# A change to a kernel

A Trainium2 kernel in Tile. Each change is traced through the code before it is run; then its result is given, and at the end why.

## The inputs

From the reference program:

~~~python
D_MODEL = 1024
BATCH = 1
SEQ = 256
DEPTH = 2
N_A_LAYERS = DEPTH // 2
N_B_LAYERS = DEPTH - N_A_LAYERS
MLSTM_HEADS = 4
MLSTM_INNER = 2 * D_MODEL
MLSTM_HEAD_DIM = MLSTM_INNER // MLSTM_HEADS
CONV_WIDTH = 4
MLSTM_CHUNK = 128
ATTN_HEADS = 16
ATTN_HEAD_DIM = D_MODEL // ATTN_HEADS
MOBA_BLOCK = 256
MOBA_TOPK = 3
MOBA_QCHUNK = 32
N_EXPERTS = 16
N_GROUPS = 4
EXPERTS_PER_GROUP = N_EXPERTS // N_GROUPS
MOE_TOPK = 2
D_FF_EXPERT = 512
MOE_ROW_BLOCK = 256
DEEPNORM_ALPHA = (2.0 * DEPTH) ** 0.25
DEEPNORM_BETA = (8.0 * DEPTH) ** -0.25
LN_EPS = 1e-5
N_MOD_PER_LAYER = 6
kernel_name = 'hybrid_mlstm_moba_groupmoe'
~~~

The reference program's inputs, by name, type and shape:

~~~text
x: float32 [1, 256, 1024]
c: float32 [1, 1024]
w_ada: float32 [1024, 14336]
b_ada: float32 [14336]
ln_g: float32 [2, 2, 1024]
ln_b: float32 [2, 2, 1024]
a_w_in: float32 [1, 1024, 4096]
a_conv_w: float32 [1, 4, 2048]
a_conv_b: float32 [1, 2048]
a_wq: float32 [1, 4, 512, 512]
a_wk: float32 [1, 4, 512, 512]
a_wv: float32 [1, 4, 512, 512]
a_w_if: float32 [1, 2048, 8]
a_b_if: float32 [1, 8]
a_gn_g: float32 [1, 2048]
a_skip: float32 [1, 2048]
a_w_out: float32 [1, 2048, 1024]
b_w_kv: float32 [1024, 2048]
b_wq: float32 [1, 1024, 1024]
b_wo: float32 [1, 1024, 1024]
moe_w_router: float32 [1024, 16]
moe_b_router: float32 [16]
moe_w_gate: float32 [2, 16, 1024, 512]
moe_w_up: float32 [2, 16, 1024, 512]
moe_w_down: float32 [2, 16, 512, 1024]
~~~

## The kernel

This version passes the check below. Parts that the changes do not touch are left out, as marked.

~~~python
from collections import deque
from contextlib import ExitStack
import numpy as np
import concourse.bass as bass
import concourse.tile as tile
from concourse import mybir
F32 = mybir.dt.float32
F32R = mybir.dt.float32r
BF16 = mybir.dt.bfloat16
I32 = mybir.dt.int32
AF = mybir.ActivationFunctionType
OP = mybir.AluOpType
AX = mybir.AxisListType
PSUM = bass.MemoryType.PSUM
P = 128
D = 1024
S = 256
NT = S // P
KD = D // P
DI = 2048
KI = DI // P
NH = 4
DH = DI // NH
AH = 16
E = 16
NG = 4
SLOTS = 64
ALPHA = (2.0 * 2) ** 0.25
EPS = 1e-5
RING = 10
RING2 = 11
EXTRA = 4
RATE = (0.9, 1.3, 0.9)
ON_PE = (2, 4, 12, 6)
WA = 3
WB = 3
AHEAD = 100
FIRST = 300
QZ = 3
LO_TAGS = ("yh", "yl", "aT", "shared")
SMALL = 1
LATE = 2
WARM = 5, 4
PIN = True
S0 = 1
GROUPS = 3
START = dict(p=(1, "P"), P=(0, "P"), v=(1, "V"), V=(0, "V"))
LOW = (), (2,), (2,), (2,)
SEQ = "dddvVd1xsd0dss", "dddvVd1xsd0dss", "dddvVd1xsd0dss"
FILL = 8, 4, 14
LEAD = 1, 4
PE_ORDER = 1, 0, 4, 3, 2
LAST = (0, 256), (256, 256), (512, 256), (768, 256)
PAST = 4
AT = 2, 6
BACC = dict(dynamic_dma_scratch_size=1024)
BIG = 1e30
def _columns(groups):
    at, span, o = {}, [], 0
    for g, names in enumerate(groups):
        o0 = o
        for n, w in names:
            at[n] = (g, o - o0, w)
            o += w
        span.append((o0, o - o0))
    return at, span, o
PC, PC_SPAN, NPC = _columns(((("c", KD), ("bada", 112), ("lng", 32), ("lnb", 32), ("wr", KD * E), ("br", E)),
                             (("cb", KI), ("gn", KI), ("skip", KI), ("cw", 4 * KI), ("wif", KI * 8), ("bif", 2))))
CS, CS_SPAN, NCS = _columns(((("ident", P), ("sel4", 1), ("iota", SLOTS), ("selr", E)),
                             (("hide", S), ("before", P), ("self", 12)), (("dist", 384),)))
def constants():
    a = np.zeros((P, NCS), np.float32)
    p = np.arange(P)[:, None]
    f = np.arange(P)[None, :]
    def put(name, v):
        g, o, w = CS[name]
        o += CS_SPAN[g][0]
        a[:, o:o + w] = v
    put("ident", np.eye(P))
    tri = np.where(p <= f, 0.0, BIG)
    put("hide", np.concatenate([tri, np.zeros((P, P))], 1))
    dd = (p - f).astype(np.float64)
    put("dist", np.concatenate([np.where(dd >= 0, dd, BIG), dd + P, np.where(dd >= 0, dd, BIG)], 1))
    put("before", (p < f))
    put("iota", np.arange(SLOTS)[None, :])
    put("sel4", p % 32 == 0)
    m = np.zeros((P, 12))
    for g in range(4):
        for j in range(4):
            m[32 * g + j, j] = 1
            m[32 * g + 4 + j, 4 + j] = 1
    put("self", m)
    m = np.zeros((P, E))
    for g in range(4):
        for j in range(E):
            m[32 * g + j, j] = 1
    put("selr", m)
    return a
class Ordered:
    pinned = False
    def __init__(self, tc, engine):
        self.tc, self.engine = tc, engine
    def __getattr__(self, name):
        f = getattr(self.engine, name)
        if not Ordered.pinned:
            return f
        def g(*a, **kw):
            return self.tc.keep_in_program_order(f(*a, **kw))
        return g
class Blocks:
    def __init__(self, parts):
        self.parts = parts
    def __getitem__(self, key):
        p, k, n = key
        size = self.parts[0].shape[1]
        i, j = (k, k + 1) if isinstance(k, int) else (k.start, k.stop)
        assert (j - 1) // size == i // size
        return self.parts[i // size][p, i % size if isinstance(k, int) else slice(i % size, (j - 1) % size + 1), n]
def body(tc, **aps):
    with ExitStack() as ctx:
        _body(ctx, tc, **aps)
def _body(ctx, tc, x, w_ada, a_w_in, a_wq, a_wk, a_wv, a_w_out, b_w_kv, b_wq, b_wo, moe_w_gate, moe_w_up,
          moe_w_down, pc, rows, cst, out):
    nc = tc.nc
    V, A, T = [Ordered(tc, e) for e in (nc.vector, nc.scalar, nc.tensor)]
    G = nc.gpsimd
    keep = ctx.enter_context(tc.tile_pool(name="keep", bufs=1))
    small = ctx.enter_context(tc.tile_pool(name="small", bufs=2))
    ring = ctx.enter_context(tc.tile_pool(name="ring", bufs=RING * 2))
    psA = ctx.enter_context(tc.tile_pool(name="psA", bufs=4, space=PSUM))
    psB = ctx.enter_context(tc.tile_pool(name="psB", bufs=4, space=PSUM))
    def bankA(name):
        return psA.tile([P, 512], F32, tag="A", name=name)
    def bankB(name):
        return psB.tile([P, 512], F32, tag="B", name=name)
    cs = {0: keep.tile([P, CS_SPAN[0][1]], F32, name="cs")}
    pk = {0: keep.tile([P, PC_SPAN[0][1]], F32, name="pk")}
    xt = keep.tile([P, NT, D], F32, name="xt")
    rw = keep.tile([P, P], F32, name="rw")
    G.memset(rw, 0.0)
    nc.sync.dma_start(pk[0][:, 0:KD], pc[:, 0:KD])
    def load_x(q):
        nc.sync.dma_start(xt[:, :, 256 * q:256 * q + 256], x[:, 256 * q:256 * q + 256].rearrange("(t p) d -> p t d", p=P))
    def C(name):
        g, o, w = CS[name]
        return cs[g][:, o:o + w]
    def K(name):
        g, o, w = PC[name]
        return pk[g][:, o:o + w]
    def load_group(pool, tiles, spans, src, g, queue=A):
        o, w = spans[g]
        tiles[g] = pool.tile([P, w], F32, name=f"group{len(tiles)}_{w}")
        queue.dma_start(tiles[g], src[:, o:o + w])
    ident = C("ident")
    more, plan = deque(), deque()
    work = []
    count = [0]
    def pieces(name, *srcs):
        count[0] += 1
        srcs = [src.rearrange("(k p) n -> p k n", p=P) for src in srcs]
        _, k, n = srcs[0].shape
        m = min(1024 // n, k)
        parts = [[] for _ in srcs]
        for i in range(k // m):
            for z, src in enumerate(srcs):
                pool = ring
                if plan and plan[0]:
                    pool = more[0]
                    more.rotate(-1)
                plan.rotate(-1)
                parts[z].append(pool.tile([P, m, n], F32, tag="w", name=f"{name}_{z}{i}"))
                nc.sync.dma_start(parts[z][i], src[:, m * i:m * i + m, :])
        return [Blocks(v) for v in parts]
    def piece(name, src):
        return pieces(name, src)[0]
    def more_rings(stack, n, name, side=None, lead=0):
        new = [stack.enter_context(tc.tile_pool(name=f"{name}{i}", bufs=1, side=side, reuse_waits="tile")) for i in range(n)]
        more.extendleft(new if side is None else new[::-1])
        make_plan(lead)
        def end():
            for p in new:
                more.remove(p)
            make_plan(0)
        stack.callback(end)
    def make_plan(lead):
        plan.clear()
        if more:
            n, m = 2 * RING + len(more) - lead, len(more)
            plan.extend([0] * lead + [(i + 1) * m // n - i * m // n for i in range(n)])
    def room(name, n):
        return [ring.tile([P, 1024], F32, tag="w", name=f"{name}{i}") for i in range(n)]
    def cols(w, j, name):
        v = [piece(f"{name}_{i}", w[512 * i:512 * i + 512, 512 * j:512 * j + 512]) for i in range(2)]
        return lambda k: v[k // 4][:, k % 4:k % 4 + 2, :]
    def split(pool, src, name, dst=None, low=None):
        if dst is None:
            dst = pool.tile([P, 2, 2, 512], F32R, tag="whl", name=name)
        with tc.high_priority(AHEAD):
            A.copy(dst[:, 0], src)
            (low or V).tensor_tensor(dst[:, 1], src, dst[:, 0].bitcast(F32), op=OP.subtract)
        return [(dst[:, 0, i, :], dst[:, 1, i, :]) for i in range(2)]
    def split_to(hi, lo, src):
        A.copy(hi, src)
        V.tensor_tensor(lo, src, hi.bitcast(F32), op=OP.subtract)
    def mm3(ps, l, r, start, stop):
        T.matmul(ps, l[0], r[0], start=start, stop=False, skip_group_check=True)
        T.matmul(ps, l[0], r[1], start=False, stop=False, skip_group_check=True)
        T.matmul(ps, l[1], r[0], start=False, stop=stop, skip_group_check=True)
    def block_cm(banks, w, act, start, stop):
        for c in range(4):
            o = banks[c // 2][:, 256 * (c % 2):256 * (c % 2) + 256]
            mm3(o, tuple(v[:, P * c:P * c + P] for v in w), act, start and c % 2 == 0, stop)
    def dense_cm(pool, w, ks, act, banks, name, part=None):
        for i in range(0, len(ks), 2):
            if part is not None and i not in part:
                continue
            pump()
            ws = split(pool, w(ks[i]), f"{name}{ks[i]}")
            for z in range(2):
                if z:
                    pump()
                block_cm(banks, ws[z], act(i + z), i + z == 0, i + z == len(ks) - 1)
    def dense_tm(pool, w, ks, act, banks, name):
        for i in range(0, len(ks), 2):
            pump()
            ws = split(pool, w(ks[i]), f"{name}{ks[i]}")
            for z in range(2):
                if z:
                    pump()
                for t in range(NT):
                    mm3(banks[t], act(i + z, t), ws[z], i + z == 0, i + z == len(ks) - 1)
    mod = keep.tile([P, 14, KD], F32, name="mod")
    coef = keep.tile([P, 8, KD], F32, name="coef")
    csil = K("c")
    epsc = keep.tile([P, 1], F32, name="epsc")
    warm = keep.tile([P, 1], F32, name="warm")
    wr = keep.tile([P, KD * E + E], F32, name="wr")
    rb = keep.tile([P, 2 * E], F32, name="rb")
    G.memset(wr, 0.0)
    ones = keep.tile([P, 1], F32, name="ones")
# ... lines 241 to 244 left out
    gaterow = {}
    before = keep.tile([P, P], BF16, name="before")
    onesq = keep.tile([P, 1], BF16, name="onesq")
    G.memset(onesq, 1.0)
    def stay_warm(n, name):
        if n:
            ps = bankB(f"warm{name}")
        for _ in range(n):
            tc.keep_in_program_order(T.matmul(ps, onesq.to_broadcast([P, P]), onesq.to_broadcast([P, 512]), start=True, stop=True))
    def shared(name):
        return keep.tile([P, 512], F32, tag="shared", name=name)
    def is_gate(j):
        return j < 12 and j % 3 == 2
    def ada_load(j, hf, i):
        return piece(f"ada{j}_{hf}_{i}", w_ada[512 * i:512 * i + 512, D * j + 512 * hf:D * j + 512 * hf + 512])
    def ada_sum(j, hf, red, accs):
# ... lines 261 to 269 left out
        if not is_gate(j):
            mr = small.tile([P, 256], F32, tag="cv", name=f"mr{j}_{hf}")
# ... lines 272 to 281 left out
    def ada_columns(j, hf, mr):
        pt = bankB(f"adat{j}_{hf}")
        q = slice(64 * hf, 64 * hf + 64)
        for b in range(2):
            T.transpose(pt[:, 64 * b:64 * b + 64], mr[q, P * b:P * b + P], ident[q, q])
        k = 4 * hf
        V.tensor_tensor(mod[:, j, k:k + 4].rearrange("p (g b) -> p b g", b=2),
                        pt[:, 0:P].rearrange("p (b g z) -> p b g z", b=2, g=2)[:, :, :, 0],
                        K("bada")[:, 8 * j + k:8 * j + k + 4].rearrange("p (g b) -> p b g", b=2), op=OP.add)
    def ada_end(j, hf, red, accs, delay):
        mr = ada_sum(j, hf, red, accs)
        for _ in range(delay):
            yield 0
        if not is_gate(j):
            ada_columns(j, hf, mr)
    def ada_steps(j, hf, nacc=1, delay=8):
        acc = [work[0].tile([P, 512], F32, tag="adacc", name=f"adacc{j}_{hf}_{i}") for i in range(nacc)]
# ... lines 299 to 309 left out
        for _ in range(delay):
            yield 0
        yield from ada_end(j, hf, ones.to_broadcast([P, 32]), acc, delay // 4)
    def ada_pe(j, hf, delay=2):
        ps = bankB(f"adapp{j}_{hf}")
        for i in range(2):
            w = ada_load(j, hf, i)
            for k in range(4):
                T.matmul(ps[32 * k:32 * k + 32, :], csil[:, 4 * i + k:4 * i + k + 1].to_broadcast([P, 32]), w[:, k, :],
                         start=(i == 0), stop=(i == 1))
        pr = work[0].tile([P, 512], F32, tag="adacc", name=f"adapr{j}_{hf}")
        A.copy(pr, ps)
        yield 8
        for _ in range(delay):
            yield 0
        yield from ada_end(j, hf, C("sel4").to_broadcast([P, 32]), [pr], delay)
    def run_all(g):
        for _ in g:
            pass
# ... lines 329 to 331 left out
    def step(g):
        try:
            return next(g)
        except StopIteration:
            return None
    def pump():
        for p in list(tail):
            if step(p[1]) is None:
                tail.remove(p)
        rate[1] = min(rate[1] + rate[0], 4.0)
        while todo and rate[1] >= 1:
            r = step(todo[0][1])
            if r:
                rate[1] -= r
            else:
                tail.append(todo.popleft())
    def ada_all(js=range(14)):
        for q in (tail, todo):
            for p in [p for p in q if p[0] in js]:
                run_all(p[1])
                q.remove(p)
    def queue(js, r):
        rate[0] = r
        todo.extend((j, (ada_pe if j in ON_PE else ada_steps)(j, hf)) for j in js for hf in range(2))
    def gate_rows(j):
        gt = keep.tile([P, D], F32, tag="gate", name=f"gate{j}")
        for h in range(2):
            pg = bankB(f"adag{j}_{h}")
            for g in range(2):
                q = 2 * h + g
                T.matmul(pg[:, 256 * g:256 * g + 256], ident[:, 32 * q:32 * q + 1].to_broadcast([P, P]), gaterow[j],
                         start=True, stop=True)
            A.activation(gt[:, 512 * h:512 * h + 512], pg, AF.Identity, bias=ones)
        return gt
    def coefs(i, ln, jsh, ks=slice(0, KD)):
        sc = coef[:, 2 * i, :]
        sh = coef[:, 2 * i + 1, :]
        V.tensor_scalar(sc[:, ks], mod[:, jsh + 1, ks], 1.0, None, op0=OP.add)
        if ln is None:
            V.tensor_copy(sh[:, ks], mod[:, jsh, ks])
        else:
            V.tensor_tensor(sh, sc, K("lnb")[:, 8 * ln:8 * ln + 8], op=OP.mult)
            V.tensor_tensor(sh, sh, mod[:, jsh, :], op=OP.add)
            V.tensor_tensor(sc, sc, K("lng")[:, 8 * ln:8 * ln + 8], op=OP.mult)
        return sc, sh
    def before_moe(layer):
# ... lines 378 to 382 left out
        t = small.tile([P, 2, KD, E], F32, tag="cv", name=f"wrt{layer}")
        for z, m in enumerate((sc, sh)):
            V.tensor_tensor(t[:, z], wk, m.unsqueeze(2).to_broadcast([P, KD, E]), op=OP.mult)
        ps = bankB(f"rb{layer}")
        T.matmul(ps[:, 0:2 * KD * E], ones.to_broadcast([P, P]), t.rearrange("p z k e -> p (z k e)"), start=True, stop=True)
        V.tensor_reduce(rb.rearrange("p (z e) -> p z e", z=2), ps[:, 0:2 * KD * E].rearrange("p (z k e) -> p z e k", z=2, k=KD),
                        axis=AX.X, op=OP.add)
        V.scalar_tensor_tensor(wr[:, 0:KD * E].rearrange("p (k e) -> p k e", e=E), rb[:, 0:E].unsqueeze(1).to_broadcast([P, KD, E]),
                               -1.0 / D, t[:, 0], op0=OP.mult, op1=OP.add)
        return gate
    def ln_rows(ln, t, scale):
        for q in range(2):
            for h in range(2):
                A.activation(t[q][:, 512 * h:512 * h + 512], ln_bank(ln, q, h, bankB), AF.Copy, scale=scale)
        return t
    def ln_bank(ln, q, h, bank):
        pg = bank(f"lnps{ln}_{q}_{h}")
        for z in range(4):
            r = 32 * q + 8 * ln + 4 * h + z
            T.matmul(pg[:, P * z:P * z + P], ident[:, r:r + 1].to_broadcast([P, P]), rw, start=True, stop=True)
        return pg
    def transposed(src, name, k2):
        pt = bankB(f"{name}{k2}")
        for kk in range(2):
            k = 2 * k2 + kk
            for t in range(NT):
                T.transpose(pt[:, 256 * kk + P * t:256 * kk + P * t + P], src[:, t, P * k:P * k + P], ident)
        return pt
    def modulated(src, emit, name):
        for k2 in range(KD // 2):
            pt = transposed(src, name, k2)
            for kk in range(2):
                emit(2 * k2 + kk, pt[:, 256 * kk:256 * kk + 256], k2 % 2)
    def affine(dst, ps, sc, sh, k, odd):
        if odd:
            V.tensor_scalar(dst, ps, sc[:, k:k + 1], sh[:, k:k + 1], op0=OP.mult, op1=OP.add)
        else:
            A.activation(dst, ps, AF.Identity, bias=sh[:, k:k + 1], scale=sc[:, k:k + 1])
    def affine_split(hi, lo, sc, sh, nm):
        def emit(k, ps, odd):
            t = small.tile([P, S], F32, tag="cv", name=f"{nm}{k}")
            affine(t, ps, sc, sh, k, odd)
            split_to(hi[:, k, :], lo[:, k, :], t)
        return emit
    def preload(func):
        ins = A.activation(warm, epsc, func)
        tc.keep_in_program_order(ins)
        return ins.ins
    def rstd_of(dst, var):
        A.activation(dst, var, AF.Sqrt, bias=epsc)
        V.reciprocal(dst, dst)
    def add_gated(t, o, n, y, gate, name, dst=xt):
        c = slice(o, o + n)
        tmp = small.tile([P, 512], F32, tag="lntmp", name=f"lntmp{name}{t}{o}")[:, 0:n]
        V.tensor_tensor(tmp, y, gate[:, c], op=OP.mult)
        V.tensor_tensor(dst[:, t, c], dst[:, t, c], tmp, op=OP.add)
    def ln_stats(src, t, name):
        st = small.tile([P, 4, 6], F32, tag="lnst", name=f"lnst{name}{t}")
        mv = small.tile([P, 2], F32, tag="lnmv", name=f"lnmv{name}{t}")
        rs = small.tile([P, 1], F32, tag="lnrs", name=f"lnrs{name}{t}")
        for i in range(4):
            V.bn_stats(st[:, i, :], src[:, t, 256 * i:256 * i + 256])
        V.bn_aggr(mv, st)
        rstd_of(rs, mv[:, 1:2])
        return mv[:, 0:1], rs
    def normalise(src, t, st, on_act=False):
        if on_act:
            nb = small.tile([P, 1], F32, tag="lnnb", name=f"lnnb{count[0]}_{t}")
            V.scalar_tensor_tensor(nb, st[0], -1.0, st[1], op0=OP.mult, op1=OP.mult)
            return A.activation(xt[:, t, :], src[:, t, :], AF.Identity, bias=nb, scale=st[1])
        return V.tensor_scalar(xt[:, t, :], src[:, t, :], st[0], st[1], op0=OP.subtract, op1=OP.mult)
    def ln_affine(row):
        for t in range(NT):
            G.tensor_tensor(xt[:, t, :], xt[:, t, :], row[0], op=OP.mult)
            G.tensor_tensor(xt[:, t, :], xt[:, t, :], row[1], op=OP.add)
    actx = ExitStack()
    wsp = actx.enter_context(tc.tile_pool(name="wsp", bufs=WA))
    work.append(actx.enter_context(tc.tile_pool(name="worka", bufs=2)))
    pa = actx.enter_context(tc.tile_pool(name="pa", bufs=1))
    pe = actx.enter_context(tc.tile_pool(name="pe", bufs=1))
    ph = pe.tile([P, KD, S], F32R, tag="hh", name="hh")
    xc, vall = {}, {}
    for n in PE_ORDER:
        if n == 4:
            pl_ = pe.tile([P, KD, S], F32R, name="hl")
        else:
            xc[n] = pe.tile([P, 4, S], F32, tag=f"xc{n}", name=f"xc{n}")
            vall[n] = pe.tile([P, NT, DH], F32, tag=f"v{n}", name=f"v{n}")
    ptx = ExitStack()
    pt1 = ptx.enter_context(tc.tile_pool(name="pt", bufs=1, side="right"))
    sT = pe.tile([P, NH, 384], F32, name="sT")
    wif = pe.tile([P, KI, 32], F32, name="wif")
    G.memset(wif, 0.0)
# ... lines 476 to 480 left out
    def start_ada_load(q):
        for m in (1, 0):
            wada[m, q] = piece(f"ada{m}_{q}", w_ada[:, D * m + 256 * q:D * m + 256 * q + 256])
            if m and q == 0:
                nc.sync.dma_start(cs[0][:, 0:P + 1], cst[:, 0:P + 1])
                load_x(0)
                nc.sync.dma_start(pk[0][:, KD:], pc[:, KD:PC_SPAN[0][1]])
            elif m:
                load_x(q)
    def start_sum(q, m, eng):
        w = wada[m, q]
        if eng == "P":
            ps = bankB(f"adas{m}_{q}")
            acc = [work[0].tile([P, 256], F32, tag="adacc", name=f"adacs{m}_{q}")]
            for k in range(KD):
                g = 32 * (k % 4)
                T.matmul(ps[g:g + 32, 0:256], csil[:, k:k + 1].to_broadcast([P, 32]), w[:, k, :],
                         start=(k < 4), stop=(k >= 4), skip_group_check=True)
                if q == 0 and k % 4 == 3:
                    stay_warm(FILL[1], f"{m}{k}")
            with tc.high_priority(FIRST):
                A.copy(acc[0], ps[:, 0:256])
        else:
            two = work[0].tile([P, 2, 256], F32, tag="adacc", name=f"adacs{m}_{q}")
            acc = [two[:, 0], two[:, 1]]
            with tc.high_priority(FIRST):
                for k in range(KD):
# ... lines 508 to 510 left out
                    else:
                        V.scalar_tensor_tensor(a, w[:, k, :], c, a, op0=OP.mult, op1=OP.add)
        sums[m, q] = acc, C("sel4") if eng == "P" else ones
    def start_mod(q, m):
        acc, red = sums[m, q]
        pt = bankB(f"adat{m}_{q}")
        with tc.high_priority(FIRST):
            for b in range(2):
                for i, a in enumerate(acc):
                    T.matmul(pt[:, b:b + 1], a[:, P * b:P * b + P], red, start=(i == 0), stop=(i == len(acc) - 1))
            k = slice(2 * q, 2 * q + 2)
            if m:
                V.scalar_tensor_tensor(sc[:, k], pt[:, 0:2], 1.0, K("bada")[:, KD + 2 * q:KD + 2 * q + 2], op0=OP.add, op1=OP.add)
            else:
                V.tensor_tensor(sh[:, k], pt[:, 0:2], K("bada")[:, k], op=OP.add)
    def start_x(q):
        x_ = small.tile([P, 2, S], F32, tag="lntmp", name=f"xT0_{q}")
        A.copy(x_, transposed(xt, "tx", q).rearrange("p (k s) -> p k s", k=2))
        return x_
    def start_emit(q, x_):
        with tc.high_priority(FIRST):
            t = [small.tile([P, S], F32, tag="cv", name=f"aff0_{q}_{kk}") for kk in range(2)]
            for kk in range(2):
                k = 2 * q + kk
                affine(ph[:, k, :], x_[:, kk, :], sc, sh, k, 0)
                affine(t[kk], x_[:, kk, :], sc, sh, k, 1)
            for kk in range(2):
                k = 2 * q + kk
                V.tensor_tensor(pl_[:, k, :], t[kk], ph[:, k, :].bitcast(F32), op=OP.subtract)
    def start_split(q):
        h = sum(z == q for z, _ in halves)
        halves[q, h] = split(wsp, win[h, 2 * q], f"win{h}_{2 * q}", low=G if h in LOW[q] else None)
    def start_loads(q):
        for h in range(3):
            win[h, 2 * q] = piece(f"win{h}_{q}", a_w_in[256 * q:256 * q + 256, 512 * h:512 * h + 512])[:, 0:2, :]
        if q == GROUPS:
            load_group(pa, pk, PC_SPAN, pc, 1, nc.sync)
            G.tensor_copy(wif[:, :, 0:8], K("wif").rearrange("p (k j) -> p k j", j=8))
            nc.sync.dma_start(cs[0][:, P + 1:], cst[:, P + 1:CS_SPAN[0][1]])
            load_group(pa, cs, CS_SPAN, cst, 1, nc.sync)
            nc.sync.dma_start(rw[0:96, :], rows)
            G.tensor_copy(before, C("before"))
    def start_dense(q, hs=range(3)):
        for h in hs:
            ws = halves[q, h] if (q, h) in halves else split(wsp, win[h, 2 * q], f"win{h}_{2 * q}")
            for z in range(2):
                k = 2 * q + z
                block_cm(banks[h], ws[z], hact(k), k == 0, k == KD - 1)
                yield
# ... lines 560 to 572 left out
    for _ in range(3 - S0):
# ... lines 574 to 592 left out
        for _ in dense:
# ... lines 594 to 597 left out
    def xm_part(h, banks=None):
# ... lines 599 to 601 left out
        xm = pt1.tile([P, 4, 3 + S], F32, tag="xm", name=f"xm{h}")
# ... lines 603 to 605 left out
        mh = pt1.tile([P, 4, S], F32R, tag="mh", name=f"mh{h}")
        ml = pt1.tile([P, 4, S], F32R, tag="ml", name=f"ml{h}")
        split_to(mh, ml, xm[:, :, 3:3 + S])
        cw = K("cw").rearrange("p (j k) -> p j k", j=4)
        cv = pa.tile([P, 4, S], F32, tag="q", name=f"cv{h}")
        for j in range(4):
            for c in range(4):
                n = 4 * h + c
                if j == 0:
                    A.activation(cv[:, c, :], xm[:, c, 0:S], AF.Identity, bias=K("cb")[:, n:n + 1], scale=cw[:, 0, n:n + 1])
                else:
                    V.scalar_tensor_tensor(cv[:, c, :], xm[:, c, j:j + S], cw[:, j, n:n + 1], cv[:, c, :], op0=OP.mult, op1=OP.add)
        A.activation(xc[h], cv, AF.Silu)
        ch = pa.tile([P, 4, S], F32R, tag="ch", name=f"ch{h}")
        cl = pt1.tile([P, 4, S], F32R, tag="cl", name=f"cl{h}")
        split_to(ch, cl, xc[h])
        return mh, ml, ch, cl
    def qkv_part(h, parts):
        mh, ml, ch, cl = parts
        wv, wq, wk = [(lambda v: lambda k: v[:, k:k + 2, :])(piece(f"w{n}{h}", w[h])) for n, w in (("v", a_wv), ("q", a_wq), ("k", a_wk))]
        banks = [bankA(f"v{h}_{t}") for t in range(NT)]
# ... lines 627 to 629 left out
        qT = pa.tile([P, 4, S], F32, tag="q", name=f"qT{h}")
        kT = pa.tile([P, 4, S], F32, tag="k", name=f"kT{h}")
# ... lines 632 to 643 left out
    def gates_part():
        pif = bankB("pif")
        for i in range(4):
            for g in range(4):
                T.matmul(pif[32 * g:32 * g + 32, 0:S], wif[:, 4 * i + g, :], xc[i][:, g, :], start=(i == 0), stop=(i == 3))
        sif = pa.tile([P, S], F32, name="sif")
        V.tensor_copy(sif, pif[:, 0:S])
        pg2 = bankB("pgates")
        T.matmul(pg2[0:NH, 0:S], C("self")[:, 0:4], sif, start=True, stop=True)
        T.matmul(pg2[0:NH, S:2 * S], C("self")[:, 4:8], sif, start=True, stop=True)
        r1 = [small.tile([NH, 2, S], F32, tag="lntmp", name=f"grow{i}") for i in range(2)]
        gi, gf, ge, gu = [r1[i // 2][:, i % 2, :] for i in range(4)]
        gl, gd = [small.tile([NH, S], F32, tag="cv", name=f"growa{i}") for i in range(2)]
        gb, gz = gd, sif[0:NH, :]
        gg, gm = ge, gu
        V.tensor_scalar(gi, pg2[0:NH, 0:S], K("bif")[0:NH, 0:1], None, op0=OP.add)
        V.tensor_scalar(gf, pg2[0:NH, S:2 * S], K("bif")[0:NH, 1:2], None, op0=OP.add)
        V.scalar_tensor_tensor(ge, gf, -1.0, gf, op0=OP.mult, op1=OP.min)
        A.activation(ge, ge, AF.Exp)
        V.tensor_scalar(gu, ge, 1.0, None, op0=OP.add)
        A.activation(gl, gu, AF.Ln)
        V.tensor_scalar(gd, gu, -1.0, None, op0=OP.add)
        V.tensor_tensor(gd, ge, gd, op=OP.subtract)
        V.reciprocal(gu, gu)
        V.tensor_tensor(gd, gd, gu, op=OP.mult)
        V.tensor_tensor(gl, gl, gd, op=OP.add)
        V.scalar_tensor_tensor(gf, gf, 0.0, gl, op0=OP.min, op1=OP.subtract)
        G.memset(gz, 0.0)
        V.tensor_tensor_scan(gb, gf, gz, 0.0, op0=OP.add, op1=OP.add)
        V.tensor_tensor(gg, gi, gb, op=OP.subtract)
        gM = pa.tile([P, S], F32, name="gM")
        G.memset(gM, 0.0)
        V.tensor_tensor_scan(gM[0:NH, :], gg, gz, 0.0, op0=OP.max, op1=OP.max)
        V.tensor_tensor(gm, gb, gM[0:NH, :], op=OP.add)
        A.activation(gm, gm, AF.Exp, scale=-1.0)
        pcol = bankB("pgcol")
        for t in range(NT):
            T.transpose(pcol[:, 8 * t:8 * t + 4], gg[:, P * t:P * t + P], ident[0:NH, 0:NH])
            T.transpose(pcol[:, 8 * t + 4:8 * t + 8], gm[:, P * t:P * t + P], ident[0:NH, 0:NH])
        gcol = pa.tile([P, NT, 8], F32, name="gcol")
        V.tensor_copy(gcol, pcol[:, 0:16].rearrange("p (t j) -> p t j", t=2))
        return gM, gcol
    def decay_part(h, gM, gcol):
        hide = C("hide")
        pm = bankB(f"pm{h}")
        T.matmul(pm[:, 0:S], ident[:, h:h + 1].to_broadcast([P, P]), gM, start=True, stop=True)
        arg = small.tile([P, 384], F32, tag="lntmp", name=f"arg{h}")
        V.scalar_tensor_tensor(arg[:, 0:S], pm[:, 0:S], gcol[:, 0, h:h + 1], hide, op0=OP.subtract, op1=OP.max)
        V.scalar_tensor_tensor(arg[:, S:384], pm[:, P:S], gcol[:, 1, h:h + 1], hide[:, 0:P], op0=OP.subtract, op1=OP.max)
        A.activation(arg, arg, AF.Exp, scale=-1.0)
        V.tensor_tensor(sT[:, h, :], sT[:, h, :], arg, op=OP.mult)
    for _ in start_dense(3, range(1)):
        pass
    parts = xm_part(0, banks[0])
    for _ in start_dense(3, range(1, 3)):
# ... lines 699 to 703 left out
        parts = nxt
# ... lines 705 to 709 left out
    def z_dense(h, part):
        if h not in zs:
            zs[h] = cols(a_w_in, 4 + h, f"wz{h}"), [(bankA if h < 2 else bankB)(f"z{h}_{i}") for i in range(2)]
        dense_cm(wsp, zs[h][0], range(KD), hact, zs[h][1], f"wz{h}_", part)
    def z_out(h):
        sz = pa.tile([P, 4, S], F32, tag=("q", "k")[h % 2], name=f"sz{h}")
        for i in range(2):
            A.activation(sz[:, 2 * i:2 * i + 2, :], zs[h][1][i].rearrange("p (a b) -> p a b", a=2), AF.Silu)
        return sz
    def z_part(h):
        z_dense(h, range(KD))
        return z_out(h)
# ... lines 722 to 729 left out
    dr = small.tile([P, S], F32, tag="cv", name="denrow")
# ... lines 731 to 734 left out
    den = pa.tile([P, NT, NH], F32, name="den")
    pdv = pdt[:, 0:S].rearrange("p (t h z) -> p t h z", t=NT, h=NH)[:, :, :, 0]
    V.scalar_tensor_tensor(den, pdv, -1.0, gcol[:, :, 4:8], op0=OP.mult, op1=OP.max)
    V.tensor_tensor(den, den, pdv, op=OP.max)
    V.reciprocal(den, den)
    den2 = pa.tile([P, NT, NH], F32, name="den2")
    V.tensor_tensor(den2, den, den, op=OP.mult)
    def num_part(h):
# ... lines 743 to 749 left out
        mv = small.tile([P, NT, 2], F32, tag="gnmv", name=f"gnmv{h}")
        for t in range(NT):
            st = small.tile([P, 6], F32, tag="gnst", name=f"gnst{h}_{t}")
            V.bn_stats(st, nums[t])
            V.bn_aggr(mv[:, t, :], st)
        sg = small.tile([P, NT], F32, tag="sg", name=f"sg{h}")
# ... lines 756 to 758 left out
        hn = pa.tile([P, NT, DH], F32, tag="ch", name=f"hn{h}")
        nb = small.tile([P, NT], F32, tag="gnnb", name=f"gnnb{h}")
# ... lines 761 to 764 left out
    def act_part(h, hn):
        hl = []
        def room_for():
            for n in ("v", "xc"):
                hl.append(pe.tile([P, 4, S], F32R, tag=f"{n}{h % 2}", name=f"a{n}{h}"))
        def split_half(c2):
            c = slice(2 * c2, 2 * c2 + 2)
            split_to(hl[0][:, c, :], hl[1][:, c, :], sz[h][:, c, :])
        if h >= 2:
            room_for()
        for c2 in range(2):
# ... lines 776 to 780 left out
            for c in range(2):
                n = 4 * h + 2 * c2 + c
                u = small.tile([P, S], F32, tag="cv", name=f"u{n}")
                A.activation(u, pt[:, 256 * c:256 * c + 256], AF.Copy, scale=K("gn")[:, n:n + 1])
                V.scalar_tensor_tensor(u, xc[h][:, n % 4, :], K("skip")[:, n:n + 1], u, op0=OP.mult, op1=OP.add)
# ... lines 786 to 794 left out
    def wout_load(h):
        return [piece(f"wout{h}_{hf}", a_w_out[512 * h:512 * h + 512, 512 * hf:512 * hf + 512]) for hf in range(2)]
    def wout_part(h, w, ahl):
        ws = {}
        late = pe.tile([P, 2, 2, 512], F32R, tag="hh", name="wlate") if h == 3 else None
# ... lines 800 to 829 left out
    def moe(layer, y, gate1, last):
        ln0 = 2 * layer
        jm = 6 * layer + 3
        with ExitStack() as mc:
            pm = mc.enter_context(tc.tile_pool(name=f"pm{layer}", bufs=1, reuse_waits="tile"))
            p2 = mc.enter_context(tc.tile_pool(name=f"pmd{layer}", bufs=2, reuse_waits="tile"))
            more_rings(mc, 2 * RING2 - len(more), f"ring2{layer}_", lead=LEAD[layer])
            sc, sh = coef[:, 2, :], coef[:, 3, :]
            pl = bankB(f"pl{layer}")
            xT = pm.tile([P, NT, KD, P], F32, tag="xe", name=f"xT{layer}")
            xh = pm.tile([P, NT, D], F32R, tag="acc", name=f"xh{layer}")
            xl = {(t, h): (keep if n == "shared" else pm).tile([P, 512], F32R, tag=n, name=f"xl{layer}_{t}{h}")
                  for (t, h), n in zip(((0, 0), (0, 1), (1, 0), (1, 1)), LO_TAGS)}
            lg = pm.tile([P, NT, E], F32, name=f"lg{layer}")
            for t in range(NT):
                for h in range(2):
                    add_gated(t, 512 * h, 512, y[t][h], gate1, f"m{layer}")
                for h in range(2):
                    pt = bankB(f"th{layer}_{t}{h}")
                    for k in range(4):
                        T.transpose(pt[:, P * k:P * k + P], xt[:, t, 512 * h + P * k:512 * h + P * k + P], ident)
                    A.copy(xT[:, t, 4 * h:4 * h + 4, :], pt.rearrange("p (k s) -> p k s", k=4))
                pr = bankB(f"pr{layer}_{t}")
# ... lines 853 to 855 left out
                lr = small.tile([P, P], F32, tag="cv", name=f"lr{layer}_{t}")
                V.tensor_copy(lr, pr[:, 0:P])
                T.matmul(pl[:, E * t:E * t + E], lr, C("selr"), start=True, stop=True)
                st = ln_stats(xt, t, f"m{layer}")
                V.scalar_tensor_tensor(lg[:, t, :], pl[:, E * t:E * t + E], st[1], rb[:, E:], op0=OP.mult, op1=OP.add)
# ... lines 861 to 863 left out
            def split_x(t):
                with tc.issue_after(end):
                    A.copy(xh[:, t, :], xt[:, t, :])
                for h in range(2):
                    c = slice(512 * h, 512 * h + 512)
                    G.tensor_tensor(xl[t, h], xt[:, t, c], xh[:, t, c].bitcast(F32), op=OP.subtract)
            split_x(0)
            def sm(nm, shape, dt=F32):
                return pm.tile([P] + shape, dt, name=f"{nm}_{layer}")
            def bc(t, n):
                return t.unsqueeze(len(t.shape)).to_broadcast(list(t.shape) + [n])
            pe = sm("pexp", [NT, E])
            s1 = sm("s1", [NT])
            s2 = sm("s2", [NT])
# ... lines 878 to 887 left out
            def losses(dst, s):
                for d, ge, lt in ((1, 0, 1), (2, 2, 2), (3, 1, 0)):
                    V.tensor_tensor(dst[:, :, d:4, ge], s[:, :, 0:4 - d], s[:, :, d:4], op=OP.is_ge)
                    V.tensor_tensor(dst[:, :, 0:4 - d, lt], s[:, :, 0:4 - d], s[:, :, d:4], op=OP.is_lt)
# ... lines 892 to 919 left out
            W = sm("W", [NT, E])
# ... lines 921 to 926 left out
            def onehot(q):
                oh = ohs[q] = pm.tile([P, NT, 4, SLOTS], F32R, tag="oh", name=f"onehot{layer}_{q}")
                for t in range(NT):
                    V.tensor_tensor(oh[:, t], bc(pos[:, t, 4 * q:4 * q + 4], SLOTS),
                                    C("iota").unsqueeze(1).to_broadcast([P, 4, SLOTS]), op=OP.is_equal)
# ... lines 932 to 940 left out
            def slots(t, e, n):
                return ohs[e // 4][:, t, e % 4:e % 4 + n, :].rearrange("p e s -> p (e s)")
            def gather(q):
                xe = pm.tile([P, KD, 256], F32, tag="xe", name=f"xe{layer}_{q}")
                for k2 in range(KD // 2):
                    if q:
                        hi = pm.tile([P, NT, S], F32R, tag=("yh", "aT")[k2 % 2], name=f"ghi{layer}_{q}{k2}")
                        lo = (small if k2 % 2 else pm).tile([P, NT, S], F32R, tag=("yl", "lntmp")[k2 % 2], name=f"glo{layer}_{q}{k2}")
# ... lines 949 to 966 left out
            def slots_T(b):
                pt = bankB(f"oT{layer}_{b}")
                for t in range(NT):
                    T.transpose(pt[:, P * t:P * t + P], slots(t, 2 * b, 2).bitcast(F32), ident)
                for t in range(NT):
                    T.matmul(pt[:, 256:256 + E], slots(t, 2 * b, 2).bitcast(F32), W[:, t, :], start=(t == 0), stop=(t == NT - 1))
                ohT[b] = p2.tile([P, S], F32R, tag="ohT", name=f"ohT{layer}_{b}")
                V.tensor_copy(ohT[b], pt[:, 0:S])
                for z in range(2):
                    V.tensor_copy(wsl[64 * z:64 * z + 64, b:b + 1], pt[64 * z:64 * z + 64, 256 + 2 * b + z:257 + 2 * b + z])
            def chunks(b):
                return ((0, 512), (512, 512)) if b < E // 2 - SMALL else LAST
# ... lines 979 to 985 left out
            def load(b, part, ahead=0):
                n = max(i for i, (c, p, _) in enumerate(order) if (c, p) == (b, part)) + 1 + ahead
                for c, p, i in order[len(ws):n]:
                    if p < 2:
                        src = [(moe_w_gate, moe_w_up)[p][layer, 2 * c + z, 512 * i:512 * i + 512, :] for z in range(2)]
                    else:
                        o, w = chunks(c)[i]
                        src = [moe_w_down[layer, 2 * c + z, :, o:o + w] for z in range(2)]
                    ws[c, p, i] = pieces(f"w{layer}_{c}_{p}{i}", *src)
            def gate_up(b, xe, p, name, between=None, bank=bankA):
                ps = bank(f"{name}{layer}_{b}")
                for k in range(KD):
                    if between and k == KD // 2:
                        between()
                    for z in range(2):
                        T.matmul(ps[64 * z:64 * z + 64, :], xe[:, k, P * (b % 2) + 64 * z:P * (b % 2) + 64 * z + 64],
                                 ws[b, p, k // 4][z][:, k % 4, :], start=(k == 0), stop=(k == KD - 1))
                return ps
            def gated(b, pg):
                a = shared(f"a{layer}_{b}")
                A.activation(a, pg, AF.Silu)
                return a
            def up_part(b, xe, a):
                pu = gate_up(b, xe, 1, "pu")
                V.tensor_tensor(a, a, pu, op=OP.mult)
            def transposed_a(b, a, tag="aT"):
                pt = bankB(f"aT{layer}_{b}")
                for k in range(4):
                    T.transpose(pt[:, P * k:P * k + P], a[:, P * k:P * k + P], ident)
                aT = pm.tile([P, 4, P], F32, tag=tag, name=f"aT{layer}_{b}")
                A.copy(aT, pt.rearrange("p (k s) -> p k s", k=4))
                return aT
            def down(b, h, py, aT):
                for k in range(4):
                    for z in range(2):
                        T.matmul(py[64 * z:64 * z + 64, :], aT[:, k, 64 * z:64 * z + 64], ws[b, 2, h][z][:, k, :],
                                 start=(k == 0), stop=(k == 3))
            def combine(b, h, y):
                o, w = chunks(b)[h]
                for t in range(NT):
                    po = bankB(f"po{layer}_{b}_{t}{h}")[:, 0:w]
                    oh = ohT[b][:, P * t:P * t + P]
                    if b == last_b:
                        T.matmul(po, oh.bitcast(F32), y, start=True, stop=True)
                        V.tensor_tensor(acc[:, t, o:o + w], acc[:, t, o:o + w], po, op=OP.add)
                    else:
                        for i in range(2):
                            T.matmul(po, oh, y[i], start=i == 0, stop=i == 1)
                        add_gated(t, o, w, po, gate, f"e{layer}_{b}_", acc)
            def outputs(b, h, py):
                o, w = chunks(b)[h]
                if b == last_b:
                    if not yg:
                        yg.append(pm.tile([P, D], F32, tag="xe", name=f"yg{layer}"))
                    y = yg[0][:, o:o + w]
                    V.scalar_tensor_tensor(y, py, wsl[:, b:b + 1], gate[:, o:o + w], op0=OP.mult, op1=OP.mult)
                    return y
                yh, yl = [pm.tile([P, w], F32R, tag=n, name=f"{n}{layer}_{b}_{h}") for n in ("yh", "yl")]
                A.activation(yh, py, AF.Copy, scale=wsl[:, b:b + 1])
                V.scalar_tensor_tensor(yl, py, wsl[:, b:b + 1], yh.bitcast(F32), op0=OP.mult, op1=OP.subtract)
                return yh, yl
            yg = []
            def down_part(*pairs):
                held = None
                for b, aT in pairs:
                    for h, (o, w) in enumerate(chunks(b)):
                        py = bankA(f"py{layer}_{b}_{h}")[:, 0:w]
                        down(b, h, py, aT)
                        if held:
                            combine(*held)
                        held = b, h, outputs(b, h, py)
                combine(*held)
            def overflow():
                with tc.tile_pool(name=f"ov{layer}", bufs=1) as po_:
# ... lines 1060 to 1063 left out
                    def next_w():
                        turn[0] += 1
                        return wts[turn[0] % 4]
# ... lines 1067 to 1073 left out
                    cnt = po_.tile([P, 1], F32, name=f"ocnt{layer}")
                    V.memset(cnt, 0.0)
                    with tc.For_i(0, E, 1) as e:
                        sel = po_.tile([P, E], F32, name=f"osel{layer}")
                        wc = po_.tile([P, NT], F32, name=f"owc{layer}")
                        V.tensor_scalar(sel, C("iota")[:, 0:E], cnt, None, op0=OP.is_equal)
                        V.tensor_scalar(cnt, cnt, 1.0, None, op0=OP.add)
                        for t in range(NT):
                            s2 = po_.tile([P, E], F32, name=f"os2{layer}_{t}")
                            V.tensor_tensor(s2, W2[:, t, :], sel, op=OP.mult)
                            V.tensor_reduce(wc[:, t:t + 1], s2, axis=AX.X, op=OP.add)
                        for t in range(NT):
# ... lines 1086 to 1100 left out
                            for h in range(2):
# ... lines 1102 to 1108 left out
                                tmp = small.tile([P, 512], F32, tag="lntmp", name=f"oy{layer}_{t}{h}")
# ... lines 1110 to 1116 left out
            acc = pm.tile([P, NT, D], F32, tag="acc", name=f"acc{layer}")
# ... lines 1118 to 1123 left out
            def rest():
                n = nc.values_load(mxi[0:1, 0:1], min_val=0, max_val=S)
                with tc.If(n > SLOTS):
                    overflow()
# ... lines 1128 to 1165 left out
    wsp = bctx.enter_context(tc.tile_pool(name="wspb", bufs=WB, reuse_waits="tile"))
    pbh = bctx.enter_context(tc.tile_pool(name="pbh", bufs=1, reuse_waits="tile"))
    pb3 = bctx.enter_context(tc.tile_pool(name="pb3", bufs=3, reuse_waits="tile"))
    work[0] = bctx.enter_context(tc.tile_pool(name="workb", bufs=2, reuse_waits="tile"))
    pb = bctx.enter_context(tc.tile_pool(name="pb", bufs=1, reuse_waits="tile"))
    ptq = ctx.enter_context(ExitStack())
    pq = ptq.enter_context(tc.tile_pool(name="pq", bufs=1, side="right"))
    qh = pq.tile([P, KD, S], F32R, name="qh")
    ql = pq.tile([P, KD, S], F32R, name="ql")
    kh = pb.tile([P, KD, S], F32R, name="kh")
    kl = pb.tile([P, KD, S], F32R, name="kl")
# ... lines 1177 to 1179 left out
    kT = pbh.tile([P, KD, S], F32, tag="kT", name="bkT")
    vv = pbh.tile([P, NT, D], F32, tag="vv", name="bv")
    qs = [pb.tile([P, 2, S], F32, name=f"qs{i}") for i in range(QZ)]
    load_group(pb, cs, CS_SPAN, cst, 2)
    dist = C("dist")
    def k_part(i):
        w = cols(b_w_kv, i, f"wk_{i}")
        banks = [bankA(f"bk{i}_{c}") for c in range(2)]
        dense_cm(wsp, w, range(KD), lambda k: (kh[:, k, :], kl[:, k, :]), banks, f"bk{i}_")
        for c in range(2):
            A.copy(kT[:, 4 * i + 2 * c:4 * i + 2 * c + 2, :], banks[c].rearrange("p (a b) -> p a b", a=2))
    def v_part(i):
        w = cols(b_w_kv, 2 + i, f"wv_{i}")
        banks = [bankA(f"bv{i}_{t}") for t in range(NT)]
        dense_tm(wsp, w, range(KD), lambda k, t: (kh[:, k, P * t:P * t + P], kl[:, k, P * t:P * t + P]), banks, f"bv{i}_")
        for t in range(NT):
            A.copy(vv[:, t, 512 * i:512 * i + 512], banks[t])
    def q_part(i):
        w = cols(b_wq, i, f"wq_{i}")
        banks = [bankA(f"bq{i}_{c}") for c in range(2)]
        dense_cm(wsp, w, range(KD), lambda k: (qh[:, k, :], ql[:, k, :]), banks, f"bq{i}_")
        for c2 in range(2):
            V.tensor_scalar(qs[(2 * i + c2) % QZ], banks[c2].rearrange("p (a b) -> p a b", a=2), 0.125, None, op0=OP.mult)
    def scores(e):
        q = qs[(e // 2) % QZ]
        sb = pb3.tile([P, 2, 384], F32, tag="sb", name=f"sb{e}")
# ... lines 1206 to 1213 left out
        mx = small.tile([P, NT, 2], F32, tag="mx", name=f"mx{e}")
        sm_ = small.tile([P, NT, 2], F32, tag="smx", name=f"smx{e}")
        parts = [(t, par, slice(P * t, P + S * t)) for t in range(NT) for par in range(2)]
# ... lines 1217 to 1224 left out
    def attend(e, sb, bank=bankA):
        po = bank(f"bo{e}")
        pT = []
        for par in range(2):
# ... lines 1229 to 1232 left out
            pT.append(work[0].tile([P, 384], F32, tag="pT", name=f"bpT{h}"))
# ... lines 1234 to 1245 left out
    lnrow = pbh.tile([P, 2, D], F32, tag="oh", name="lnrow")
    ln_affine(ln_rows(1, [lnrow[:, q, :] for q in range(2)], ALPHA))
    oh_ = pbh.tile([P, KD, S], F32R, tag="oh", name="oh_")
    ol_ = pbh.tile([P, KD, S], F32R, name="ol_")
# ... lines 1250 to 1275 left out
    def wo_mm(t, hf, k, wp):
        mm3(yB[t][hf], (oh_[:, k, P * t:P * t + P], ol_[:, k, P * t:P * t + P]), wp, k == 0, k == KD - 1)
# ... lines 1278 to 1288 left out
    late = [pbh.tile([P, 2, 2, 512], F32R, tag=n, name=f"{n}_wo") for n in ("kT", "vv")]
# ... lines 1290 to 1302 left out
_BIG = ['x', 'w_ada', 'a_w_in', 'a_wq', 'a_wk', 'a_wv', 'a_w_out', 'b_w_kv', 'b_wq', 'b_wo', 'moe_w_gate', 'moe_w_up',
        'moe_w_down']
_OUT = (S, D)
# ... lines 1306 to 1315 left out
    parts = dict(c=ch(i["c"]), bada=ch(i["b_ada"][None]), lng=ch(i["ln_g"].reshape(4, D)), lnb=ch(i["ln_b"].reshape(4, D)),
                 cb=ch(i["a_conv_b"]), gn=ch(i["a_gn_g"]), skip=ch(i["a_skip"]), cw=ch(i["a_conv_w"][0]),
                 wif=ck(i["a_w_if"][0]), wr=ck(i["moe_w_router"]), bif=b, br=np.broadcast_to(i["moe_b_router"][None], (P, E)))
# ... lines 1319 to 1322 left out
def kernel(**inputs):
# ... lines 1324 to 1328 left out
    for n, a in arr.items():
        feeds[f"in_{n}_dram"] = a
        args[n] = nc.dram_tensor(f"in_{n}_dram", a.shape, mybir.dt.from_np(a.dtype), kind="ExternalInput").ap()
    args["out"] = nc.dram_tensor("out_0_dram", _OUT, F32, kind="ExternalOutput").ap()
# ... lines 1333 to 1337 left out
~~~

## The check

Each version is built for the chip and then run in the instruction-level simulator with its race detector on. The run must end, and the outputs must be finite and agree with the reference within bounds. A version can fail by a data race, a semaphore race, a deadlock, NaN or inf, wrong values, a read of memory that it has not written, or a refusal by the build. The simulator fills memory that was never written with NaN and refuses most reads of bytes that still belong to an earlier tile. Tile gives a tile its slot at its first write; tiles of one tag take their slots in the order in which the code first writes them, while other ready work may be reordered; a deadlock over slots is found when the kernel is built. The race detector takes semaphore waits and drains, with what follows from them, as order. Queue order serves between TensorE's matmuls and transposes, except in the row-tile case below; on another engine it does not order a compute instruction's write after an earlier compute instruction's read, whatever the distance. It also counts as data races, when nothing orders them, two engines on one PSUM bank and 32-partition quadrant, reads included; two matmuls from different row tiles of one tiling mode into one bank and quadrant; and two Pool instructions in which different Q7 cores both read or both write the same 16 partitions, the cores being counted from each operand's start partition. A wait on an engine's compute instruction covers its earlier compute instructions. Most reads of SBUF or PSUM bytes last written under another tensor's name are refused, padding included.

## Change 1, to the kernel above

~~~diff
--- before.py
+++ after.py
@@ -28,7 +28,7 @@
 ALPHA = (2.0 * 2) ** 0.25
 EPS = 1e-5
 RING = 10
-RING2 = 11
+RING2 = 21
 EXTRA = 4
 RATE = (0.9, 1.3, 0.9)
 ON_PE = (2, 4, 12, 6)
@@ -65,8 +65,8 @@
         span.append((o0, o - o0))
     return at, span, o
 PC, PC_SPAN, NPC = _columns(((("c", KD), ("bada", 112), ("lng", 32), ("lnb", 32), ("wr", KD * E), ("br", E)),
-                             (("cb", KI), ("gn", KI), ("skip", KI), ("cw", 4 * KI), ("wif", KI * 8), ("bif", 2))))
-CS, CS_SPAN, NCS = _columns(((("ident", P), ("sel4", 1), ("iota", SLOTS), ("selr", E)),
+                             (("wif", KI * 8), ("cb", KI), ("gn", KI), ("skip", KI), ("cw", 4 * KI), ("bif", 2))))
+CS, CS_SPAN, NCS = _columns(((("ident", P), ("sel4", 1), ("iota", SLOTS), ("selr", E), ("pick", 20), ("low", 1)),
                              (("hide", S), ("before", P), ("self", 12)), (("dist", 384),)))
 def constants():
     a = np.zeros((P, NCS), np.float32)
@@ -84,6 +84,13 @@
     put("before", (p < f))
     put("iota", np.arange(SLOTS)[None, :])
     put("sel4", p % 32 == 0)
+    m = np.zeros((P, 20))
+    for r in range(16):
+        m[r, r] = m[64 + r, r] = 1
+    for q in range(4):
+        m[32 * q, 16 + q] = m[32 * q + 16, 16 + q] = 1
+    put("pick", m)
+    put("low", -((p % 32) // 16))
     m = np.zeros((P, 12))
     for g in range(4):
         for j in range(4):
@@ -138,6 +145,8 @@
     xt = keep.tile([P, NT, D], F32, name="xt")
     rw = keep.tile([P, P], F32, name="rw")
     G.memset(rw, 0.0)
+    lnr = keep.tile([P, 512], F32R, name="lnr")
+    pick = keep.tile([P, 20], F32R, name="pick")
     nc.sync.dma_start(pk[0][:, 0:KD], pc[:, 0:KD])
     def load_x(q):
         nc.sync.dma_start(xt[:, :, 256 * q:256 * q + 256], x[:, 256 * q:256 * q + 256].rearrange("(t p) d -> p t d", p=P))
@@ -355,12 +364,15 @@
         todo.extend((j, (ada_pe if j in ON_PE else ada_steps)(j, hf)) for j in js for hf in range(2))
     def gate_rows(j):
         gt = keep.tile([P, D], F32, tag="gate", name=f"gate{j}")
+        parts = small.tile([P, 512], F32R, tag="lntmp", name=f"gp{j}")
+        hi, hl = parts[:, 0:256], parts[:, 256:512]
+        V.tensor_copy(hi, gaterow[j])
+        V.scalar_tensor_tensor(hl, hi.bitcast(F32), C("low"), gaterow[j], op0=OP.mult, op1=OP.add)
         for h in range(2):
             pg = bankB(f"adag{j}_{h}")
             for g in range(2):
                 q = 2 * h + g
-                T.matmul(pg[:, 256 * g:256 * g + 256], ident[:, 32 * q:32 * q + 1].to_broadcast([P, P]), gaterow[j],
-                         start=True, stop=True)
+                T.matmul(pg[:, 256 * g:256 * g + 256], pick[:, 16 + q:17 + q].to_broadcast([P, P]), hl, start=True, stop=True)
             A.activation(gt[:, 512 * h:512 * h + 512], pg, AF.Identity, bias=ones)
         return gt
     def coefs(i, ln, jsh, ks=slice(0, KD)):
@@ -397,9 +409,8 @@
         return t
     def ln_bank(ln, q, h, bank):
         pg = bank(f"lnps{ln}_{q}_{h}")
-        for z in range(4):
-            r = 32 * q + 8 * ln + 4 * h + z
-            T.matmul(pg[:, P * z:P * z + P], ident[:, r:r + 1].to_broadcast([P, P]), rw, start=True, stop=True)
+        r = 8 * q + 2 * ln + h
+        T.matmul(pg, pick[:, r:r + 1].to_broadcast([P, P]), lnr, start=True, stop=True)
         return pg
     def transposed(src, name, k2):
         pt = bankB(f"{name}{k2}")
@@ -471,8 +482,6 @@
     ptx = ExitStack()
     pt1 = ptx.enter_context(tc.tile_pool(name="pt", bufs=1, side="right"))
     sT = pe.tile([P, NH, 384], F32, name="sT")
-    wif = pe.tile([P, KI, 32], F32, name="wif")
-    G.memset(wif, 0.0)
     win = {}
     banks = [[(bankA, bankB)[h // 2](f"xm{h}_{i}") for i in range(2)] for h in range(3)]
     hact = lambda k: (ph[:, k, :], pl_[:, k, :])
@@ -545,10 +554,16 @@
             win[h, 2 * q] = piece(f"win{h}_{q}", a_w_in[256 * q:256 * q + 256, 512 * h:512 * h + 512])[:, 0:2, :]
         if q == GROUPS:
             load_group(pa, pk, PC_SPAN, pc, 1, nc.sync)
-            G.tensor_copy(wif[:, :, 0:8], K("wif").rearrange("p (k j) -> p k j", j=8))
             nc.sync.dma_start(cs[0][:, P + 1:], cst[:, P + 1:CS_SPAN[0][1]])
             load_group(pa, cs, CS_SPAN, cst, 1, nc.sync)
-            nc.sync.dma_start(rw[0:96, :], rows)
+            nc.sync.dma_start(rw[64:96, :], rows[64:96, :])
+            lnf = room("lnf", 1)[0][:, 0:512]
+            G.memset(lnf, 0.0)
+            for o in (0, 64):
+                nc.sync.dma_start(lnf[o:o + 16, :], rows[0:64, :].rearrange("(r z) n -> r (z n)", z=4))
+            G.tensor_copy(lnr, lnf)
+            G.tensor_tensor(lnr[64:P, :], lnf[64:P, :], lnr[64:P, :].bitcast(F32), op=OP.subtract)
+            G.tensor_copy(pick, C("pick"))
             G.tensor_copy(before, C("before"))
     def start_dense(q, hs=range(3)):
         for h in hs:
@@ -645,7 +660,7 @@
         pif = bankB("pif")
         for i in range(4):
             for g in range(4):
-                T.matmul(pif[32 * g:32 * g + 32, 0:S], wif[:, 4 * i + g, :], xc[i][:, g, :], start=(i == 0), stop=(i == 3))
+                T.matmul(pif[32 * g:32 * g + 32, 0:S], pk[1][:, 32 * i + 8 * g:32 * i + 8 * g + 32], xc[i][:, g, :], start=(i == 0), stop=(i == 3))
         sif = pa.tile([P, S], F32, name="sif")
         V.tensor_copy(sif, pif[:, 0:S])
         pg2 = bankB("pgates")
@@ -833,7 +848,7 @@
         with ExitStack() as mc:
             pm = mc.enter_context(tc.tile_pool(name=f"pm{layer}", bufs=1, reuse_waits="tile"))
             p2 = mc.enter_context(tc.tile_pool(name=f"pmd{layer}", bufs=2, reuse_waits="tile"))
-            more_rings(mc, 2 * RING2 - len(more), f"ring2{layer}_", lead=LEAD[layer])
+            more_rings(mc, RING2 - len(more), f"ring2{layer}_", lead=LEAD[layer])
             sc, sh = coef[:, 2, :], coef[:, 3, :]
             pl = bankB(f"pl{layer}")
             xT = pm.tile([P, NT, KD, P], F32, tag="xe", name=f"xT{layer}")
~~~

### Trace

1. The diff, hunk by hunk.
- `RING2` 11 → 21; used in `more_rings` in `moe`.
- `PC` group 1 now starts with `wif` (128 columns); `CS` group 0 gains `pick` (20) and `low` (1).
- `constants` fills `pick` and `low`.
- New `keep` tiles `lnr` [P, 512] and `pick` [P, 20], both F32R.
- `gate_rows`: new tile `parts` (tag `lntmp`), two VectorE ops, matmul `pick` × `hl` into bank tag B.
- `ln_bank`: four matmuls on `rw` become one, `pick` × `lnr`, 512 columns.
- The `wif` tile and its GpSimd memset go.
- `start_loads`: `rw` load shrinks to 64:96; `lnf` taken from `ring` (tag `w`); memset, two DMAs, three GpSimd ops.
- `gates_part`: the stationary operand is a 32-column window of `pk[1]`.
- `more_rings` count: `RING2 - len(more)`.

2. Space. The extra ring count goes from 22 − len(more) to 21 − len(more): one 4096-byte pool fewer. `keep` grows by 2048 (`lnr`), 80 (`pick`) and 84 (`cs`). `pe` loses `wif`, 16 × 32 × 4 = 2048 bytes. The first phase grows by under 300 bytes, the MoE phases shrink by about 1.9 KiB, and the attention phase holds about 2.2 KiB more. The totals cannot be formed from the printed lines. `parts` is 2048 bytes, the size `lntmp` already has in `add_gated`.

3. Layout. `K` and `C` go through `PC` and `CS` by name. Group 0 of `CS` is now 128+1+64+16+20+1 = 230 columns; `cs[0][:, P + 1:]` is loaded from `cst[:, P + 1:CS_SPAN[0][1]]`, which covers `pick` (209:229) and `low` (229). `lay_out` is partly left out; the printed `parts = dict(...)` is keyed by name.

4. `gates_part`. Windows: i=0, g=0 → 0:32; i=1, g=2 → 48:80; i=3, g=3 → 120:152. Chunk k = 4i+g starts at 8k, so the first 8 columns are `wif` of chunk k, as before. Group 1 is 128+16+16+16+64+2 = 242 wide, so 152 is in range, and `load_group` writes all of it. Output rows 32g+8 to 32g+31 now hold finite products rather than zeros. Do they leak? `self` is 1 only at rows 32g+j and 32g+4+j, j<4; the other rows meet zeros, and finite × 0 = 0. `gz = sif[0:NH, :]` is overwritten by `G.memset(gz, 0.0)`. Both operands remain F32.

5. `rw`. Rows 0:64 now stay at the memset's zero. The printed reader, `ln_bank`, used r = 32q+8ln+4h+z ≤ 63 and no longer reads `rw`. Rows 64:96 are still loaded; their reader sits in lines left out (`ada_sum` is partly left out).

6. `lnf` values. `rows` has 128 columns (`rw` is [P, P]). `(r z) n -> r (z n)` with z=4 gives 16 rows of 512. Old row 32q+8ln+4h+z = 4(8q+2ln+h)+z, so the new r = 8q+2ln+h matches; its maximum is 8+6+1 = 15. Partitions 0:16 and 64:80 get the same data after `G.memset(lnf, 0.0)` on `[:, 0:512]`, and only those 512 columns are read. `G.tensor_copy(lnr, lnf)` writes all 128 partitions; the subtract leaves lnf − lnr on 64:128. `pick[:, r]` has ones at r and 64+r, so the matmul adds high and low parts. One matmul of 512 fp32 columns fills one bank.

7. Ring slot for `lnf`. It is first written in code order among tag `w`, and its readers depend only on the memset and two DMAs. The memset needs an earlier slot released; those earlier tiles are `wada` and `win` pieces. `LOW` puts the low half of split h=2 for q=1..3 on GpSimd. Could the memset block a split that frees its slot? Tile places an instruction in a queue once a slot is free for it, so ready splits go first; the calling order (lines 560 to 597) is left out. No cycle shows in the printed lines.

8. `gate_rows` values. `low` is 0 on partitions 32q to 32q+15 and −1 on 32q+16 to 32q+31. So `hl` = gaterow on the first sixteen and gaterow − hi on the second, each rounded to F32R on write. Column 16+q of `pick` selects 32q and 32q+16: rounded value plus remainder. This needs partition 32q+16 of `gaterow[j]` to repeat 32q. `ada_end` passes `red` broadcast to 32 columns, which makes the 32 rows of that product equal; the writing lines of `ada_sum` are left out, so whether the 32 rows of a group stay equal is not shown. The old matmul already streamed all 128 partitions, so all are written. The VectorE inputs all start at partition 0. `hi` and `hl` are disjoint, and both are written before the matmul. The two `start=True` matmuls per bank use disjoint columns and never accumulate. `parts` is released after its four matmuls.

9. The new GpSimd instructions and their neighbours, in order:
- a. `G.memset(lnf, 0.0)`: writes 0:128.
- b. `G.tensor_copy(lnr, lnf)`: reads `lnf` 0:128, writes `lnr` 0:128. Counted from partition 0, partitions 64:80 belong to core 4.
- c. `G.tensor_tensor(lnr[64:P, :], lnf[64:P, :], lnr[64:P, :].bitcast(F32), ...)`: operands start at 64, so by the check's counting, 64:80 belongs to core 0, 80:96 to core 1, and so on.
- d. `G.tensor_copy(pick, C("pick"))` and e. `G.tensor_copy(before, ...)`: start at 0, other bytes.

So b and c both read `lnf` 64:128 and both write `lnr` 64:128 with different cores. The Trainium skill, GPSIMD Engine Reference, says consecutive Pool instructions are no barrier between cores, and that a wait on the producer's completion semaphore is needed. Is there one? c reads `lnr`, which b writes: a read-after-write on the same tile, for which Tile emits a semaphore wait. That wait on b's completion orders both the shared read and the shared write.

10. Other pairs with c. Against a: a writes `lnf`, the DMAs wait on a, b waits on the DMAs, c waits on b, so a precedes c. After c: no later GpSimd instruction touches `lnr`; its reader is TensorE, behind a wait on c. d and e share no bytes with c, but the rule as the check words it counts the same 16 partitions: c writing 64:80 with core 0 next to d writing it with core 4 needs an order too. The printed lines leave open whether Tile adds it.

11. Removed work. The `wif` memset and copy go with waits on `pk[1]`'s DMA; the matmul now waits on that DMA directly. Tile regenerates its waits.

12. Legality. `pick` and `lnr` are F32R, produced by engine writes, so no casting DMA occurs; `lnf` loads are F32 to F32. GpSimd touches SBUF only. Both operands of the new matmuls are F32R with 128 output partitions. On a zero-stride F32R stationary operand the Trainium skill does not say; this is a possible build refusal, not shown.

13. Weighing. Indices agree with the old ones, and so do values if the rows in step 8 are equal; every new read has a writer under its name, and no certain fault appears. The riskiest new access is c, on partitions 64:128 next to b; its own read of `lnr[64:P, :]` closes it through the read-after-write wait. Possible faults, in order met: a build refusal (space in the attention phase, the broadcast F32R operand), then a Pool core race around c. A pass is expected.

Verdict before the run: it passes the check (chance of passing: 66 in 100).

### Result

The version passed the check.

## Why change 1 passed

A near version deadlocked:

~~~text
DeadlockException: Deadlock detected!
Tile gl2_3145 (needed by I-3147, InstTensorScalarPtr from kernel.py::370) is waiting for a slot of tag 'cv' of pool 'small' (bufs=2); all of that tag's slots are held by gh2_3144, mr7_0_3138.
Tile lnps0_0_0_3397 (needed by I-3398, InstMatmult from kernel.py::413) is waiting for a slot of tag 'A' of pool 'psA' (bufs=4); all of that tag's slots are held by y0_0_2319, y0_1_2320, y1_0_2321, y1_1_2322.
[cut]
~~~

From that version to this one:

~~~diff
--- before.py
+++ after.py
@@ -365,6 +365,6 @@
     def gate_rows(j):
         gt = keep.tile([P, D], F32, tag="gate", name=f"gate{j}")
-        hi = small.tile([P, 256], F32R, tag="cv", name=f"gh{j}")
-        hl = small.tile([P, 256], F32R, tag="cv", name=f"gl{j}")
+        parts = small.tile([P, 512], F32R, tag="lntmp", name=f"gp{j}")
+        hi, hl = parts[:, 0:256], parts[:, 256:512]
         V.tensor_copy(hi, gaterow[j])
         V.scalar_tensor_tensor(hl, hi.bitcast(F32), C("low"), gaterow[j], op0=OP.mult, op1=OP.add)
~~~

The tightest place is the scratch in `gate_rows`. `V.scalar_tensor_tensor(hl, hi.bitcast(F32), ...)` reads `hi` while writing `hl`, so both are live at once.

The near version took them as two tiles of tag `cv`, and `small` has `bufs=2`. The message shows one slot held by `gh2_3144` and the other by `mr7_0_3138`, so `gl2_3145` got none. `gh2` is released only after the instruction that writes `gl2`. `mr7_0` is written in `ada_sum` and, after the `yield 0` delay in `ada_end`, read by `ada_columns`.

The message is cut before the cycle closes. Likely the tag B bank of `ada_columns` comes in code order after the `adag` banks, whose matmuls read `hl`. The wait of `lnps0_0_0_3397` is likely downstream: the `y` banks hold tag A until `add_gated` has the gate.

The rule comes from the code and the message: when none of the tiles that hold a tag's slots can be released before another tile of that tag is written, they must all fit in `bufs`, or the build deadlocks. `parts = small.tile([P, 512], F32R, tag="lntmp", ...)` holds both halves in one 2048-byte slot and takes no `cv` slot. `mr` stands in the passing kernel too; there `gate_rows` asked for no `cv` tile. A single `cv` tile was not run. The simulator pass settles nothing about the chip.

The trace in hindsight. The pass was reached without testing the risk that the near version shows. Step 8 notes that `parts` is released after four matmuls and step 2 checks its size, but no step counts the holders of `lntmp` or `cv` at the `gate_rows` call. Steps 4, 6, 8 and 9 carried the forecast.

Steps 3, 5, 7 and 8 rested on left-out lines; step 7 also guessed how Tile queues a waiting instruction. For the check, the result settles three of the open doubts: space fits, the broadcast F32R operand builds, and no Pool race is reported around the subtract on `lnr[64:P, :]`.

To carry over. When a change adds scratch tiles under an existing tag, count how many must be live together against the pool's `bufs`, including tiles that a suspended generator holds across its yields, such as `mr` in `ada_end`.
